# A change to a kernel

A Trainium2 kernel in raw Bass. Each change is traced through the code before it is run; then its result is given, and at the end why.

## The inputs

From the reference program:

~~~python
D_MODEL = 1024
BATCH = 1
SEQ = 512
DEPTH = 1
HEAD_DIM = 64
Q_BLOCK = 128
NSA_Q_HEADS = 8
NSA_KV_GROUPS = 2
NSA_HPG = NSA_Q_HEADS // NSA_KV_GROUPS
CMP_BLOCK = 32
CMP_STRIDE = 16
CMP_HIDDEN = 4 * HEAD_DIM
SLC_BLOCK = 64
N_SELECT = 16
N_LOCAL_FORCED = 2
WIN = 512
DIL_PATTERNS = ((128, 1), (512, 4), (2048, 16))
DIL_HPG = 4
DIL_HEADS = DIL_HPG * len(DIL_PATTERNS)
REL_BUCKETS = 32
REL_MAX_DIST = 2048
N_HEADS_TOTAL = NSA_Q_HEADS + DIL_HEADS
D_FF = 2816
EPS = 1e-6
NEG = -1e30
BIG = 1e30
NSA_Q_W = NSA_Q_HEADS * HEAD_DIM
NSA_KV_W = NSA_KV_GROUPS * HEAD_DIM
DIL_W = DIL_HEADS * HEAD_DIM
PROJ_WIDTHS = (NSA_Q_W, NSA_KV_W, NSA_KV_W, NSA_KV_W, NSA_KV_W, NSA_KV_W, NSA_KV_W,
               3 * NSA_Q_HEADS, DIL_W, DIL_W, DIL_W, D_MODEL, D_MODEL)
PROJ_WIDTH = sum(PROJ_WIDTHS)
BRANCH_A_W = NSA_Q_W
BRANCH_B_W = DIL_HPG * HEAD_DIM
kernel_name = "hybrid_nsa_dilated_macaron_block"
_drawn_inputs = setup_inputs
def setup_inputs(seed: int = 0) -> dict:
    key = jax.random.key(seed)
    ks = jax.random.split(key, 24)
    def w(k, shape, fan_in):
        return jax.random.normal(k, shape, jnp.float32) * fan_in ** -0.5
    def gain(k):
        return 1.0 + 0.05 * jax.random.normal(k, (DEPTH, D_MODEL), jnp.float32)
    L = DEPTH
    return {
        "x": jax.random.normal(ks[0], (BATCH, SEQ, D_MODEL), jnp.float32),
        "ffn1_norm_pre": gain(ks[1]),
        "ffn1_w_gu": w(ks[2], (L, D_MODEL, 2 * D_FF), D_MODEL),
        "ffn1_w_down": w(ks[3], (L, D_FF, D_MODEL), D_FF),
        "ffn1_norm_post": gain(ks[4]),
        "mix_norm_pre": gain(ks[5]),
        "w_in": w(ks[6], (L, D_MODEL, PROJ_WIDTH), D_MODEL),
        "cmp_pos_k": 0.1 * jax.random.normal(ks[7], (L, CMP_BLOCK, HEAD_DIM), jnp.float32),
        "cmp_w1_k": w(ks[8], (L, CMP_BLOCK * HEAD_DIM, CMP_HIDDEN), CMP_BLOCK * HEAD_DIM),
        "cmp_w2_k": w(ks[9], (L, CMP_HIDDEN, HEAD_DIM), CMP_HIDDEN),
        "cmp_pos_v": 0.1 * jax.random.normal(ks[10], (L, CMP_BLOCK, HEAD_DIM), jnp.float32),
        "cmp_w1_v": w(ks[11], (L, CMP_BLOCK * HEAD_DIM, CMP_HIDDEN), CMP_BLOCK * HEAD_DIM),
        "cmp_w2_v": w(ks[12], (L, CMP_HIDDEN, HEAD_DIM), CMP_HIDDEN),
        "w_branch_nsa": w(ks[13], (L, BRANCH_A_W, D_MODEL), BRANCH_A_W),
        "w_branch_dil": w(ks[14], (L, BRANCH_B_W, D_MODEL), BRANCH_B_W),
        "w_out": w(ks[15], (L, D_MODEL, D_MODEL), D_MODEL),
        "mix_norm_post": gain(ks[16]),
        "ffn2_norm_pre": gain(ks[17]),
        "ffn2_w_gu": w(ks[18], (L, D_MODEL, 2 * D_FF), D_MODEL),
        "ffn2_w_down": w(ks[19], (L, D_FF, D_MODEL), D_FF),
        "ffn2_norm_post": gain(ks[20]),
        "rel_bias": 0.1 * jax.random.normal(ks[21], (REL_BUCKETS, N_HEADS_TOTAL), jnp.float32),
    }
def setup_inputs(seed=0):
    import zlib
    import numpy as np
    out = dict(_drawn_inputs(seed))
    spreads = {}
    factors = {'cmp_pos_k': 5.941, 'ffn2_norm_post': 3.745}
    for name, (base, spread) in spreads.items():
        noise = np.random.default_rng([zlib.crc32(name.encode()), seed]).standard_normal(out[name].shape)
        drawn = base * np.exp(spread * noise) if base else spread * noise
        out[name] = __import__('jax').numpy.asarray(drawn.astype(out[name].dtype))
    for name, factor in factors.items():
        out[name] = (out[name] * factor).astype(out[name].dtype)
    return out
~~~

## The kernel

This version passes the check below. Parts that the changes do not touch are left out, as marked.

~~~python
import itertools
import math
import concourse.bass as bass
import numpy as np
from concourse import mybir
F32 = mybir.dt.float32
F32R = mybir.dt.float32r
ALU = mybir.AluOpType
ACT = mybir.ActivationFunctionType
AX_X = mybir.AxisListType.X
P = 128
S, D, F = 512, 1024, 2816
NT = S // P
KD = D // P
KF = F // P
HD = 64
# ... lines 17 to 25 left out
BIGGEST = 3e38
# ... lines 27 to 120 left out
def layer_kernel(nc, x, g1_pre, w1_gu, w1_down, g1_post, gm_pre, w_in, pos_k, cw1_k, cw2_k,
# ... lines 122 to 133 left out
    x_tok = at("x_tok", 0, [NT, D])
    xn_hi = at("xn_hi", 16 * K, [KD, S], F32R)
    xn_lo = at("xn_lo", 32 * K, [KD, S], F32R)
# ... lines 137 to 175 left out
    wg_raw = at("wg_raw", R + 68 * K, [KD, 24])
    wg = at("wg", R + 68 * K + 768, [KD, 48], F32R)
# ... lines 178 to 202 left out
    sig = at("sig", R + 16 * K, [2 * KD, S])
# ... lines 204 to 220 left out
    ident = small("ident", [P])
    stack = small("stack", [HD + 24])
    eps = small("eps", [1])
    gains = small("gains", [3, KD])
# ... lines 225 to 241 left out
    ps = nc.alloc_psum_tensor("ps", [P, 8, S], F32)
# ... lines 243 to 250 left out
    c_dram = nc.dram_tensor("dilated_weights", [S, 8], F32, kind="Internal").ap()
    sem = lambda name: nc.alloc_semaphore(name)
    raw_loaded = [sem("raw_loaded0"), sem("raw_loaded1")]
    hi_half, g1_loaded = sem("hi_half"), sem("g1_loaded")
    o_ready, w_half = sem("o_ready"), sem("w_half")
    g_scaled, up_scaled = sem("g_scaled"), sem("up_scaled")
    hi_ready, lo_ready, w_used = sem("hi_ready"), sem("lo_ready"), sem("w_used")
    x_loaded = [sem(f"x_loaded{q}") for q in range(4)]
    w0_loaded = [sem(f"w0_loaded{q}") for q in range(3)]
    w0_hi, w0_lo = sem("w0_hi"), sem("w0_lo")
    small_loaded, gains_loaded, x_sums = sem("small_loaded"), sem("gains_loaded"), sem("x_sums")
    consts, vec_filled, vec_stored = sem("consts"), sem("vec_filled"), sem("vec_stored")
    tab_negated, rows_stored = sem("tab_negated"), sem("rows_stored")
    xT_done = sem("xT_done")
    act_read, dve_read = sem("act_read"), sem("dve_read")
    h_ready, hhi_ready, hlo_ready = sem("h_ready"), sem("hhi_ready"), sem("hlo_ready")
    y_done, y_squared, y_sd_ready = sem("y_done"), sem("y_squared"), sem("y_sd_ready")
    y_rstd_ready, y_scaled, gain_loaded, y_half_ready = (
# ... lines 269 to 274 stand in the diff
    out_stored = sem("out_stored")
    biases_loaded, bias_n_loaded, cmp_loaded = sem("biases_loaded"), sem("bias_n_loaded"), sem("cmp_loaded")
    wg_loaded, wg_hi_ready, wg_lo_ready = sem("wg_loaded"), sem("wg_hi_ready"), sem("wg_lo_ready")
    gn_done, gates_ready = sem("gn_done"), sem("gates_ready")
    pairs_loaded, blk_ready, bhi_ready, blo_ready = [sem("pair_k_loaded"), sem("pair_v_loaded")], sem("blk_ready"), sem("bhi_ready"), sem("blo_ready")
    hid_ready, c2_done, kc_ready = sem("hid_ready"), sem("c2_done"), sem("kc_ready")
    stack_ready, gates_exp = sem("stack_ready"), sem("gates_exp")
    hidT_done, hidT_ready, g_row_ready, gT_done = sem("hidT_done"), sem("hidT_ready"), sem("g_row_ready"), sem("gT_done")
    s_done, s_biased, p_ready, pT_done, pT_ready, o_read = (
        sem("s_done"), sem("s_biased"), sem("p_ready"), sem("pT_done"), sem("pT_ready"), sem("o_read"))
    yc_ready = sem("yc_ready")
    branch_added = sem("branch_added")
    stats_stored, stats_loaded, e_in, e_ready, c_ready, c_stored, c_loaded = (
        sem("stats_stored"), sem("stats_loaded"), sem("e_in"), sem("e_ready"), sem("c_ready"), sem("c_stored"), sem("c_loaded"))
    w2_loaded = sem("w2_loaded")
    vdl_loaded = sem("vdl_loaded")
    v_stored, v_loaded = sem("v_stored"), sem("v_loaded")
    cT_gains = sem("gains_transposed")
# ... lines 293 to 313 left out
    xn = (xn_hi, xn_lo)
# ... lines 315 to 324 left out
    def weights_of(f, i, u, b):
# ... lines 326 to 330 left out
        if name[0] == "B":
            k0, c0 = (int(name[1]) - 1) * 4, (int(name[2]) - 1) * P
            return v[:, k0:k0 + 4, c0:c0 + P]
# ... lines 334 to 359 left out
    def paired_views(dst, c):
        out = []
        for h in range(2):
            to = dst[:, ring_slot(c), :].rearrange("p (k h g d) -> p k h g d", h=2, g=2, d=HD)[:, :, h]
            of = ring_raw[:, c % 2, :].rearrange("p (k g h d) -> p k g h d", h=2, g=2, d=HD)[:, :, :, h]
            out.append((to, of))
# ... lines 366 to 372 left out
    X_BANKS = ((2, 3, 4, 5, 6, 7, 2, 3), (0, 1, 4, 5, 6, 7, 0, 1), (2, 3, 4, 5, 6, 7, 2, 3))
    def xlo_event(r, m):
        return xlo_ready, KD * r + m + 1
    def b_event(m):
        return (b_done, m + 1) if m < KD - 1 else (w_used, BDIL + 1)
# ... lines 378 to 393 left out
    def wait_pT_free(engine, u):
        if 2 <= u < N0 + 2:
            engine.wait_ge(pv_done, u - 1)
        elif u >= N0 + 4:
            engine.wait_ge(pv_done, u - 3)
    block = nc.Block()
    with block:
        @block.sync
        def _(sp):
            def load_x(q):
                cols = slice(q * 256, q * 256 + 256)
                sp.dma_start(x_tok[:, :, cols], x[:, cols].rearrange("(t p) c -> p t c", p=P)).then_inc(x_loaded[q], 16)
            def load(i, c, first, second):
                if not (isinstance(i, int) and 2 * i + c < 2):
                    sp.wait_ge(lo_ready, 2 * i + (c - 1))
                for dst, src in (first, second):
# ... lines 410 to 421 left out
            def load_cols(n, w, c0):
                v = view(n, 256)
                src = by_k(w[:, c0:c0 + 256])
                load(0, n, (v[:, 0:4, :], src[:, 0:4, :]), (v[:, 4:8, :], src[:, 4:8, :]))
            def load_two(n, w, c0, c1):
                v = view(n, 256)
                load(0, n, (v[:, :, 0:P], by_k(w[:, c0:c0 + P])), (v[:, :, P:256], by_k(w[:, c1:c1 + P])))
# ... lines 429 to 481 left out
            for j in range(2 * NT):
                t, cols = j // 2, slice(j % 2 * S, j % 2 * S + S)
                sp.wait_ge(*((o_ready, j + 1) if t < NT - 1 else (o_last, j % 2 + 1)))
                sp.dma_start(out[t * P:t * P + P, cols], x_tok[:, t, cols]).then_inc(out_stored, 16)
            sp.wait_ge(out_stored, 16 * 2 * NT)
        @block.gpsimd
        def _(pool):
            pool.memset(ident[:, :], 0.0).then_inc(consts, 1)
# ... lines 490 to 492 left out
            pool.affine_select(out=ident[:, :], in_=ident[:, :], compare_op=ALU.not_equal, fill=1.0,
# ... lines 494 to 497 left out
            pool.tensor_tensor(stack[:, 0:HD], ident[:, 0:HD], ident[:, HD:P], ALU.add).then_inc(stack_ready, 1)
            pool.tensor_tensor(stack[0:48, HD:HD + 24], ident[0:48, 0:24], ident[0:48, 24:48], ALU.add).then_inc(stack_ready, 1)
# ... lines 500 to 505 left out
            def add_x(p):
                for j in range(2 * (NT - 1)):
                    t, cols = j // 2, slice(j % 2 * S, j % 2 * S + S)
                    pool.wait_ge(z_ready, 2 * (NT - 1) * p + j + 1)
                    pool.tensor_tensor(x_tok[:, t, cols], y_gained[:, t % 2, cols], x_tok[:, t, cols],
                                       ALU.add).then_inc(x_new if p < 2 else o_ready, 1)
# ... lines 512 to 517 left out
            pool.tensor_scalar(neg_tab[0:20, :], tab[0:20, :], -1.0, None, ALU.mult).then_inc(tab_negated, 1)
# ... lines 519 to 582 left out
            for g in range(3):
                for r in range(4):
                    c = e_n[:, 0, r, :] if g == 0 else c_p[:, r, g - 1, :]
                    pool.tensor_tensor(o_dil[:, g, r, :, :], o_dil[:, g, r, :, :],
                                       c.unsqueeze(2).broadcast_to([P, SLOTS, HD]), ALU.mult).then_inc(odil_scaled, 1)
# ... lines 588 to 597 left out
        def _(act):
            def hi(i, c, paired=False):
# ... lines 600 to 602 left out
                for dst, src in paired_views(ring_hi, c) if paired else [(ring_hi[:, ring_slot(c), :], ring_raw[:, c % 2, :])]:
                    e = act.activation(dst, src, ACT.Copy)
                e.then_inc(hi_ready, 1)
            def hi_half_of(n, h, paired=False):
                if paired:
                    dst, src = paired_views(ring_hi, n)[h]
                else:
                    half = slice(h * (W // 2), (h + 1) * (W // 2))
                    dst, src = ring_hi[:, ring_slot(n), half], ring_raw[:, n % 2, half]
                act.activation(dst, src, ACT.Copy).then_inc(hi_ready if h else hi_half, 1)
            def hi_halves(n, paired=False):
                act.wait_ge(raw_loaded[n % 2], 32 * (n // 2 + 1))
                act.wait_ge(w_used, n - 1)
                for h in range(2):
                    hi_half_of(n, h, paired)
            def root():
                act.activation(sd[:, :], x_ss[:, :], ACT.Sqrt, scale=1.0 / D, bias=eps[:, :]).then_inc(sd_ready, 1)
            def warm_root():
# ... lines 621 to 628 stand in the diff
                    if r == 0:
                        for q in range(4):
                            act.wait_ge(x_loaded[q], 16)
                    if t >= 2:
                        act.wait_ge(x_sums, NT * r + t - 1)
                    act.activation(squares[:, t % 2, :], x_tok[:, t, :], ACT.Square, accum_out=x_ss[:, t:t + 1]).then_inc(x_sums, 1)
                act.wait_ge(x_sums, NT * (r + 1))
            def take_y(p):
                spread = 1.0 if p == 1 else 4.0
                for j in range(2 * NT):
                    t = j // 2
                    act.wait_ge(*y_event(p, j))
                    if j >= 2:
                        act.wait_ge(y_squared, 2 * NT * p + j - 1)
                    act.activation(squares[:, 0, j % 2 * S:j % 2 * S + S], ps[:, j, :], ACT.Square,
                                   accum_out=y_ss[:, j:j + 1]).then_inc(y_squared, 1)
                    if j % 2:
                        act.wait_ge(y_squared, 2 * NT * p + j + 1)
                        act.wait_ge(y_half_ready, NT * p + t + 1)
                        act.activation(y_sd[:, t:t + 1], y_ss[:, j:j + 1], ACT.Sqrt, scale=spread / D,
                                       bias=y_half[:, t:t + 1]).then_inc(y_sd_ready, 1)
            def ffn(base, f, p):
# ... lines 651 to 654 left out
                def hi_mixed(b):
                    if b in (X11, X12):
                        act.wait_ge(x_normed, 4 * f + (3 if b == X11 else 4))
                    elif b != X22:
# ... lines 659 to 661 left out
                    act.activation(x_hi[b][:, :, :], x_source(b), ACT.Copy).then_inc(sx_hi, 1)
                def hi_block(i, u, b):
# ... lines 664 to 668 left out
                    act.activation(by_tile(block_at(0, f, b)), weights_of(f, i, u, b), ACT.Copy).then_inc(
# ... lines 670 to 674 left out
                def hi_h(n):
                    act.wait_ge(h_ready, UP * f + 2 * n + 2)
                    act.wait_ge(w_used, base + CLASSIC if n < 4 else first_down + n - 3)
                    act.activation(h_hi[:, n % 4, :], hT[:, 2 * n * S:2 * (n + 1) * S], ACT.Copy).then_inc(hhi_ready, 1)
                def seed(i, u):
# ... lines 680 to 683 left out
                    act.activation(y, x, ACT.Copy).then_inc(y_seeded, 1)
                def mixed(i, u, ahead=7, extra={}):
# ... lines 686 to 693 left out
                    act.activation(z_part[:, :], z, ACT.Copy).then_inc(z_taken, 1)
# ... lines 695 to 698 left out
                    act.activation(t_part[:, :], y, ACT.Copy).then_inc(t_taken, 1)
# ... lines 700 to 761 left out
            for i, g in enumerate((g1_pre, gm_pre, g2_pre)):
                act.dma_start(gains_row[i * KD:i * KD + KD, :], g.rearrange("(m p) -> m p", p=P)).then_inc(gains_loaded if i else g1_loaded, 16)
            for i, pos in enumerate((pos_k, pos_v)):
                act.dma_start(gains_row[3 * KD + 16 * i:3 * KD + 16 * i + 16, :],
# ... lines 766 to 768 left out
            def hi_first(q):
                act.wait_ge(w0_loaded[q] if q < 3 else raw_loaded[0], 32)
                quarter = slice(q * S, q * S + S)
                act.activation(ring_hi[:, ring_slot(0), quarter], ring_raw[:, 0, quarter], ACT.Copy).then_inc(w0_hi if q < 3 else hi_ready, 1)
# ... lines 773 to 780 left out
            for h in range(2):
                half = slice(h * (W // 2), (h + 1) * (W // 2))
                act.activation(ring_hi[:, ring_slot(1), half], ring_raw[:, 1, half], ACT.Copy).then_inc(hi_ready if h else w0_hi, 1)
# ... lines 784 to 786 left out
            for m in range(KD):
# ... lines 788 to 793 left out
            for i in range(NPROJ):
# ... lines 795 to 797 left out
                elif i:
                    hi(0, n + 2)
                if i == 1:
                    act.wait_ge(wg_loaded, 16)
                    act.activation(wg[:, :, 0:24], wg_raw[:, :, :], ACT.Copy).then_inc(wg_hi_ready, 1)
                if i in (6, 8):
                    act.wait_ge(blk_ready, 2 if i == 6 else 4)
                    act.activation((kb if i == 6 else vb)[:, :, 0:64], blk[:, :, :], ACT.Copy).then_inc(bhi_ready, 1)
            for step, (kind, i) in enumerate(MIX_ENDS):
                act.wait_ge(w_used, MIX + step + 1)
                if (kind, i) in (("c", 1), ("c", 3)):
                    act.activation(hid_row[:, i // 2, :, :].rearrange("p c j -> p (c j)"), ps[:, 4 + i // 2, 0:256],
                                   ACT.Copy).then_inc(hid_ready, 1)
# ... lines 811 to 815 left out
                if kind == "v" and i % 2:
                    for t in ((0, 1), (2, 3))[i // 2]:
                        e = act.activation(v_of(i, t), ps[:, V_BANK[i // 2][t], :], ACT.Copy, scale=rstd[:, t:t + 1])
# ... lines 819 to 830 left out
            def exps(u):
# ... lines 832 to 834 left out
                elif u >= N0 + 4:
# ... lines 836 to 838 left out
                if NDU <= u < N0:
                    act.activation(p_sb[:, u % 2, 0:256], s_sb[:, u % 2, 0:256], ACT.Exp, scale=-1.0).then_inc(p_ready, 1)
                    return
                c0 = 0
                for row in ALL[u]:
                    c1 = c0 + P * len(row[3])
                    least, den = stats_of(u)(row)
                    e = act.activation(p_of(u)[:, c0:c1], s_sb[:, u % 2, c0:c1], ACT.Exp, bias=least,
                                       scale=-1.0, accum_out=den)
                    c0 = c1
                e.then_inc(p_ready, 1)
            def take_second_pT(u):
                act.wait_ge(pT_done, u + 1)
                wait_pT_free(act, u)
                act.activation(pT_of(u), ps[:, 4 + u % 2, :], ACT.Copy).then_inc(pTb_ready, 1)
            def take_cmp_pT(u):
                act.wait_ge(pT_done, u + 1)
                wait_pT_free(act, u)
                act.activation(pT_of(u)[:, 0:256], ps[:, 4 + u % 2, 0:256], ACT.Copy).then_inc(pTc_ready, 1)
            def take_oT(j, b):
# ... lines 859 to 861 left out
                act.activation(oT_sb[:, b, :], ps[:, 6 + b, :], ACT.Copy).then_inc(oT_ready, 1)
            def take_o(u):
# ... lines 864 to 866 left out
                act.activation(o_dil[:, j // SLOTS, r0:r0 + rows, j % SLOTS, :],
                               heads2(ps[:, 6 + u % 2, 0:HD * rows]), ACT.Copy).then_inc(o_read, 1)
            for u in range(NU + 8):
# ... lines 870 to 879 left out
                if u == 1:
                    act.wait_ge(c2_done, 1)
                    for g in range(NSA_G):
                        rows = slice(g * HD, g * HD + HD)
                        act.activation(kc_pad[rows, g, :], ps[rows, 6, 256 + g * CPAD:256 + g * CPAD + CPAD], ACT.Copy)
                    for h in range(HPG):
                        rows = slice(h * CPAD, (h + 1) * CPAD)
                        e = act.activation(vc_diag[rows, :, h * HD:h * HD + HD], heads2(ps[rows, 6, 3 * P:4 * P]), ACT.Copy)
                    e.then_inc(kc_ready, 1)
                if u == 2:
                    act.wait_ge(gn_done, 1)
                    act.wait_ge(v_stored, 16)
                    act.activation(gates_row[0:48, :], ps[0:48, 7, :], ACT.Copy).then_inc(g_row_ready, 1)
                if u == 8:
                    act.wait_ge(gn_scaled, 1)
                    every = gates[:, :, :, :].rearrange("p t h b -> p (t h b)")
                    act.activation(every, every, ACT.Exp, scale=-1.0).then_inc(gates_exp, 1)
# ... lines 897 to 900 left out
                if u == N0 + 12:
                    act.wait_ge(e_in, 1)
                    act.activation(e_n[:, :, :, :], e_n[:, :, :, :], ACT.Exp, scale=-1.0).then_inc(e_ready, 1)
            hi(0, GATE + 2)
            for i in range(NGATE):
# ... lines 906 to 911 left out
                if i == 4:
                    for c in range(2):
                        act.wait_ge(yd_summed, 3 * (c + 1))
                        act.activation(yd_hi[:, c, :], yd[:, c, :], ACT.Copy).then_inc(ydhi_ready, 1)
                if i == 6:
                    for c in range(4):
                        act.wait_ge(ynT_done, c + 1)
                        act.activation(yn_hi[:, c, :], ps[:, 4 + c, :], ACT.Copy).then_inc(ynhi_ready, 1)
            hi(0, BDIL + 2)
            for i in range(2):
                for m in range(4 * i, 4 * i + 4):
                    act.wait_ge(merged, m + 1)
                    act.activation(xn_hi[:, m, :], mrg[:, m % 2, 1, :], ACT.Copy).then_inc(mhi_ready, 1)
# ... lines 925 to 930 left out
            for m in range(KD):
# ... lines 932 to 937 left out
        def _(dve):
# ... lines 939 to 943 left out
            def lo(i, c, paired=False):
# ... lines 945 to 948 left out
                    whole, rounded = paired_views(ring_lo, c), [dst for dst, _ in paired_views(ring_hi, c)]
                for (dst, src), r in zip(whole, rounded):
                    e = dve.tensor_tensor(dst, src, f32(r), ALU.subtract)
                e.then_inc(lo_ready, 1)
            def lo_half_of(n, h, count, paired=False):
                dve.wait_ge(*((hi_ready, n + 1) if h else (hi_half, count)))
                if paired:
                    (dst, src), r = paired_views(ring_lo, n)[h], paired_views(ring_hi, n)[h][0]
                else:
                    half = slice(h * (W // 2), (h + 1) * (W // 2))
                    dst, src, r = ring_lo[:, ring_slot(n), half], ring_raw[:, n % 2, half], ring_hi[:, ring_slot(n), half]
                return dve.tensor_tensor(dst, src, f32(r), ALU.subtract)
            def lo_halves(n, count, paired=False):
                lo_half_of(n, 0, count, paired).then_inc(w_half, 1)
                lo_half_of(n, 1, count, paired).then_inc(lo_ready, 1)
            def invert(i):
                dve.wait_ge(sd_ready, i + 1)
# ... lines 966 to 974 stand in the diff
                def half(t):
                    dve.wait_ge(y_squared, 2 * NT * p + 2 * t + 1)
                    dve.tensor_scalar(y_half[:, t:t + 1], y_ss[:, 2 * t:2 * t + 1], spread / D, least, ALU.mult,
                                      ALU.add).then_inc(y_half_ready, 1)
                def invert_y(t):
                    dve.wait_ge(y_sd_ready, NT * p + t + 1)
                    dve.reciprocal(y_rstd[:, t:t + 1], y_sd[:, t:t + 1]).then_inc(y_rstd_ready, 1)
                    dve.wait_ge(y_rstd_ready, NT * p + t + 1)
                def free(t):
                    if t >= 2:
                        dve.wait_ge(x_new if p < 2 else o_ready, (2 * (NT - 1) * p if p < 2 else 0) + 2 * (t - 1))
                for t in range(NT - 1):
                    half(t)
                    invert_y(t)
                    free(t)
                    for c in range(2):
                        cols = slice(c * S, c * S + S)
                        dve.scalar_tensor_tensor(out=y_gained[:, t % 2, cols], in0=ps[:, 2 * t + c, :], scalar=y_rstd[:, t:t + 1],
                                                 in1=gain_rows[:, cols], op0=ALU.mult, op1=ALU.mult).then_inc(z_ready, 1)
                t = NT - 1
                half(t)
                free(t)
                for c in range(2):
                    cols = slice(c * S, c * S + S)
                    dve.wait_ge(y_squared, 2 * NT * p + 2 * t + c + 1)
                    dve.tensor_tensor(y_gained[:, t % 2, cols], ps[:, 2 * t + c, :], gain_rows[:, cols], ALU.mult).then_inc(y_scaled, 1)
                invert_y(t)
                for c0, c1 in ((0, 256), (256, S), (S, D)) if p < 2 else ((0, S), (S, D)):
# ... lines 1003 to 1008 stand in the diff
                    slot = (base + n) % 2
                    dve.wait_ge(w_used, base + n + 1)
                    dve.tensor_tensor(silu_g[:, n % 2, :], ps[:, 2 * slot, :], rb[:, :], ALU.mult).then_inc(g_scaled, 1)
                    dve.tensor_tensor(h_f32[:, n % 2, :], ps[:, 2 * slot + 1, :], rb[:, :], ALU.mult).then_inc(up_scaled, 1)
                def gate(n):
                    dve.wait_ge(act_read, (0, PAIR_FFN2)[f] + n + 1)
                    dve.wait_ge(up_scaled, CLASSIC * f + n + 1)
                    dve.tensor_tensor(hT[:, n * S:n * S + S], silu_g[:, n % 2, :], h_f32[:, n % 2, :], ALU.mult).then_inc(h_ready, 1)
                def up(n):
                    scale(n)
                    gate(n)
                X_ALL = ((x_21[:, :, :], 0, 256), (x_22[:, :, :], 4, 256), (x_sum[X11][:, :, :], 0, 0), (x_sum[X12][:, :, :], 4, 0))
                def join_x(j):
                    dst, k0, t0 = X_ALL[j]
                    dve.wait_ge(*xlo_event(p, KD - 1))
                    dve.tensor_tensor(dst, f32(xn_hi[:, k0:k0 + 4, t0:t0 + 256]), f32(xn_lo[:, k0:k0 + 4, t0:t0 + 256]),
                                      ALU.add).then_inc(x_joined, 1)
                def norm_x(j):
                    ap, _, t0 = X_ALL[j]
                    dve.wait_ge(x_joined, 4 * f + j + 1)
                    dve.tensor_tensor(ap, ap, rb[:, t0:t0 + 256].unsqueeze(1).broadcast_to([P, 4, 256]),
                                      ALU.mult).then_inc(x_normed, 1)
                def mix_x(which):
                    dve.wait_ge(x_normed, 4 * f + 4)
                    x11, x12, s1, s2, s3 = [x_sum[b][:, :, :] for b in (X11, X12, S1, S2, S3)]
                    if which == 0:
                        dve.tensor_tensor(s1, x_21[:, :, :], x_22[:, :, :], ALU.add).then_inc(x_mixed, 1)
                        dve.tensor_tensor(s3, x11, x_21[:, :, :], ALU.subtract).then_inc(x_mixed, 1)
                    else:
                        dve.wait_ge(x_mixed, 4 * f + 2)
                        dve.tensor_tensor(s2, s1, x11, ALU.subtract).then_inc(x_mixed, 1)
                        dve.wait_ge(x_mixed, 4 * f + 3)
                        dve.tensor_tensor(x_21[:, :, :], x12, s2, ALU.subtract).then_inc(x_mixed, 1)
                def lo_mixed(b):
                    dve.wait_ge(sx_hi, 7 * f + X_ORDER.index(b) + 1)
                    dve.tensor_tensor(x_lo[b][:, :, :], x_source(b), f32(x_hi[b][:, :, :]), ALU.subtract).then_inc(sx_lo, 1)
                def lo_block(i, u, b):
# ... lines 1046 to 1049 left out
                    dve.tensor_tensor(by_tile(block_at(1, f, b)), weights_of(f, i, u, b), f32(by_tile(block_at(0, f, b))),
                                      ALU.subtract).then_inc(blk_lo[b] if b < 6 else lo_ready, 1)
                def mix_weights(i, u):
                    b11, b12, _, b22 = [ring_raw[:, u % 2, :].rearrange("p (k c) -> p k c", c=256)[:, k0:k0 + 4, c0:c0 + P]
                                        for k0 in (0, 4) for c0 in (0, P)]
# ... lines 1055 to 1059 left out
                    dve.tensor_tensor(t1, b12, b11, ALU.subtract).then_inc(t_ready[T1], 1)
                    dve.tensor_tensor(t3, b22, b12, ALU.subtract).then_inc(t_ready[T3], 1)
# ... lines 1062 to 1064 left out
                def mix_last(i, u):
                    b21 = ring_raw[:, u % 2, :].rearrange("p (k c) -> p k c", c=256)[:, 4:8, 0:P]
                    dve.wait_ge(t_ready[T2], of_step(f, i, u))
                    dve.tensor_tensor(weights_of(f, i, u, T4), b21, weights_of(f, i, u, T2), ALU.subtract).then_inc(t_ready[T4], 1)
                def lo_h(n):
                    dve.wait_ge(hhi_ready, DOWN * f + n + 1)
                    both = slice(2 * n * S, 2 * (n + 1) * S)
                    dve.tensor_tensor(hT_lo[:, both], hT[:, both], f32(h_hi[:, n % 4, :]), ALU.subtract).then_inc(hlo_ready, 1)
                def mixed(i, u, ahead=7, extra={}):
# ... lines 1074 to 1104 left out
                    dve.tensor_tensor(hT[:, at_j], silu_g[:, v, :], h_f32[:, v, :], ALU.mult).then_inc(h_ready, 1)
# ... lines 1106 to 1142 left out
                scale(CLASSIC - 1)
# ... lines 1144 to 1167 left out
            dve.tensor_copy(gains[:, 0, :], ps[:, 5, 0:KD]).then_inc(gains_ready, 1)
            dve.wait_ge(gains_ready, 1)
            def lo_first(q):
                dve.wait_ge(*((w0_hi, q + 1) if q < 3 else (hi_ready, 1)))
                quarter = slice(q * S, q * S + S)
                dve.tensor_tensor(ring_lo[:, ring_slot(0), quarter], ring_raw[:, 0, quarter], f32(ring_hi[:, ring_slot(0), quarter]),
                                  ALU.subtract).then_inc(w0_lo if q < 3 else lo_ready, 1)
            for q in range(4):
                lo_x(0, 2 * q)
                lo_first(q)
                lo_x(0, 2 * q + 1)
            for h in range(2):
                dve.wait_ge(*((hi_ready, 2) if h else (w0_hi, 4)))
                half = slice(h * (W // 2), (h + 1) * (W // 2))
                dve.tensor_tensor(ring_lo[:, ring_slot(1), half], ring_raw[:, 1, half], f32(ring_hi[:, ring_slot(1), half]),
                                  ALU.subtract).then_inc(lo_ready if h else w0_lo, 1)
            dve.wait_ge(cT_gains, 2)
            dve.tensor_copy(gains[:, 1:3, :].rearrange("p a b -> p (a b)"), ps[:, 6, KD:3 * KD])
            chain(dve.tensor_copy(posT[:, :, :].rearrange("p a b -> p (a b)"), ps[:, 6, 3 * KD:3 * KD + 32]))
# ... lines 1187 to 1193 stand in the diff
            lo(0, PROJ + 2)
            dve.wait_ge(*xlo_event(1, KD - 1))
            chain(dve.memset(vc_diag[:, :, :], 0.0))
            chain(dve.memset(kc_pad[:, :, :], 0.0))
            invert(1)
            chain(dve.tensor_copy(rb[:, :], ps[:, 7, :]))
            def take(dst, n, scale, strided):
                for c in range(2):
                    to, of, by = dst[:, c, :], ps[:, 2 * (n % 2) + c, :], rb[:, :]
                    if strided:
                        to = to.rearrange("p (r l) -> p l r", r=4)
                        of, by = of.rearrange("p (l r) -> p l r", r=4), by.rearrange("p (l r) -> p l r", r=4)
                    e = dve.scalar_tensor_tensor(out=to, in0=of, scalar=scale, in1=by, op0=ALU.mult, op1=ALU.mult)
                e.then_inc(dve_read, 1)
            def blocks(i, pair):
                dve.wait_ge(pairs_loaded[i], 64)
                if i == 0:
# ... lines 1211 to 1222 left out
            for i in range(NPROJ):
# ... lines 1224 to 1229 left out
                elif i < 4:
                    take(kv4[:, 2 * (i - 2):2 * (i - 2) + 2, :], n, 1.0, False)
                elif i < 7:
# ... lines 1233 to 1237 left out
                if i == 1:
                    dve.wait_ge(wg_hi_ready, 1)
                    dve.tensor_tensor(wg[:, :, 24:48], wg_raw[:, :, :], f32(wg[:, :, 0:24]), ALU.subtract).then_inc(wg_lo_ready, 1)
                if i in (5, 7):
                    blocks((i - 5) // 2, pair_k if i == 5 else pair_v)
                if i in (6, 8):
                    b = kb if i == 6 else vb
                    dve.wait_ge(bhi_ready, (i - 4) // 2)
                    dve.tensor_tensor(b[:, :, 64:P], blk[:, :, :], f32(b[:, :, 0:64]), ALU.subtract).then_inc(blo_ready, 1)
            for step, (kind, i) in enumerate(MIX_ENDS):
# ... lines 1248 to 1250 left out
                if kind == "v" and i % 2:
                    for t in ((2, 3), (0, 1))[i // 2]:
                        e = dve.tensor_scalar(v_of(i, t), ps[:, V_BANK[i // 2][t], :], rstd[:, t:t + 1], None, ALU.mult)
# ... lines 1254 to 1261 left out
            def add_bias(u):
# ... lines 1263 to 1265 left out
                if NDU <= u < N0:
# ... lines 1267 to 1269 left out
                    dve.tensor_tensor(s_sb[:, u % 2, 0:256].rearrange("p (g h n) -> p h g n", g=NSA_G, n=CPAD),
                                      sc.rearrange("p (h g n) -> p h g n", g=NSA_G, n=CPAD),
                                      nm_c[:, t % 2, :].rearrange("p (h g) -> p h g", g=NSA_G).unsqueeze(3)
                                      .broadcast_to([P, HPG, NSA_G, CPAD]), ALU.subtract).then_inc(s_biased, 1)
                    return
                c0 = 0
                for row in ALL[u]:
                    c1 = c0 + P * len(row[3])
                    least, _ = stats_of(u)(row)
                    e = dve.tensor_tensor_reduce(out=s_sb[:, u % 2, c0:c1], in0=ps[:, u % 4, c0:c1], in1=bias_of(row),
                                                 scale=1.0, scalar=BIGGEST, op0=ALU.add, op1=ALU.min, accum_out=least)
                    c0 = c1
                e.then_inc(s_biased, 1)
            def take_pT(u):
# ... lines 1284 to 1286 left out
                if u == 4:
                    dve.tensor_tensor(gates[:, :, :, :].rearrange("p t h b -> p t (h b)"),
                                      ps[:, 4 + u % 2, w:w + NT * 24].rearrange("p (t c) -> p t c", t=NT),
                                      rstd[:, :].unsqueeze(2).broadcast_to([P, NT, 24]), ALU.mult).then_inc(gn_scaled, 1)
# ... lines 1291 to 1298 left out
            def cmp_factors(t):
# ... lines 1300 to 1303 left out
                chain(dve.tensor_tensor(f_c[:, t, :], f_c[:, t, :], gates[:, t, :, 0], ALU.mult))
                if t == 0:
                    chain(dve.tensor_scalar(f_c[:, t, :], f_c[:, t, :], valid[:, :], None, ALU.mult))
            def cmp_out(t):
                dve.wait_ge(pv_done, NDU + t + 1)
                dve.tensor_tensor(y_nsa[:, t, :, :], heads2(ps[:, 6 + t % 2, :]), spread_head(f_c[:, t, :], HD),
                                  ALU.mult).then_inc(yc_ready, 1)
            def take_branch(j, b):
# ... lines 1312 to 1316 left out
                chain(dve.tensor_tensor(f2, f2, gates[:, :, j::HPG, 1 + b], ALU.mult))
                if j:
                    dve.wait_ge(branch_added, 2 * (j - 1) + b + 1)
                dve.tensor_tensor(heads2(o_tmp[:, b, :]), heads2(ps[:, 6 + b, :]),
                                  f.unsqueeze(2).broadcast_to([P, 8, HD]), ALU.mult).then_inc(o_nsa_read, 1)
            def dil_weights():
# ... lines 1323 to 1326 left out
                for g in range(3):
                    e = dve.tensor_tensor(e_n[:, g, :, :], st(g, 0), w_n[:, :, :], ALU.subtract)
                e.then_inc(e_in, 1)
            def dil_norm():
                st = lambda g, k: st_0[:, :, k, :] if g == 0 else st_n[:, :, 2 * (g - 1) + k, :]
                dve.wait_ge(e_ready, 1)
                chain(dve.tensor_tensor(w_n[:, :, :], e_n[:, 0, :, :], st(0, 1), ALU.mult))
                for g in (1, 2):
                    chain(dve.tensor_tensor(st(g, 1), e_n[:, g, :, :], st(g, 1), ALU.mult))
                    chain(dve.tensor_tensor(w_n[:, :, :], w_n[:, :, :], st(g, 1), ALU.add))
                chain(dve.reciprocal(w_n[:, :, :], w_n[:, :, :]))
                for g in (1, 2):
                    dve.tensor_tensor(c_n[:, :, g - 1, :], e_n[:, g, :, :], w_n[:, :, :], ALU.mult)
                dve.tensor_tensor(e_n[:, 0, :, :], e_n[:, 0, :, :], w_n[:, :, :], ALU.mult).then_inc(c_ready, 1)
# ... lines 1341 to 1360 left out
            def scale_gate(i):
                dve.wait_ge(w_used, GATE + i + 1)
                for c in range(2):
                    e = dve.tensor_tensor(sig[:, 2 * i + c, :], ps[:, 2 * (i % 2) + c, :], rb[:, :], ALU.mult)
# ... lines 1365 to 1386 left out
            for i in range(NGATE):
# ... lines 1388 to 1406 left out
                if i == 4:
                    for c in range(2):
                        dve.wait_ge(ydhi_ready, c + 1)
                        dve.tensor_tensor(yd_lo[:, c, :], yd[:, c, :], f32(yd_hi[:, c, :]), ALU.subtract).then_inc(ydlo_ready, 1)
                if i == 6:
                    for c in range(4):
                        dve.wait_ge(ynhi_ready, c + 1)
                        dve.tensor_tensor(yn_lo[:, c, :], ps[:, 4 + c, :], f32(yn_hi[:, c, :]), ALU.subtract).then_inc(ynlo_ready, 1)
            for m in range(KD):
# ... lines 1416 to 1418 left out
                dve.wait_ge(*b_event(m))
                dve.tensor_tensor(sig[:, KD + m, :], sig[:, KD + m, :], ps[:, 4 + m % 4, :], ALU.mult).then_inc(b_gated, 1)
            lo(0, BDIL + 2)
            for m in range(KD):
                dve.wait_ge(*a_event(m))
                if m == 0:
                    dve.wait_ge(b_gated, KD)
                dve.tensor_tensor(mrg[:, m % 2, 0, :], sig[:, m, :], ps[:, m % 4, :], ALU.mult).then_inc(a_gated, 1)
                dve.wait_ge(a_gated, m + 1)
                dve.tensor_tensor(mrg[:, m % 2, 1, :], mrg[:, m % 2, 0, :], sig[:, KD + m, :], ALU.add).then_inc(merged, 1)
                for done in ([m - 1] if m else []) + ([m] if m == KD - 1 else []):
                    dve.wait_ge(mhi_ready, done + 1)
                    dve.tensor_tensor(xn_lo[:, done, :], mrg[:, done % 2, 1, :], f32(xn_hi[:, done, :]),
                                      ALU.subtract).then_inc(mlo_ready, 1)
                if m % 4 == 3:
                    lo(0, BNSA + m // 4 + 2)
            lo(0, OUT + 2)
# ... lines 1436 to 1442 stand in the diff
            ffn(FFN2, 1, 2)
        @block.tensor
        def _(pe):
            def part(kind, slot, k0, width):
                return ring[kind][:, slot, k0:k0 + width]
            def cols_step(slot, norm=None, between={}, pair=None, quarters={}):
                for k in range(KD):
                    if k in between:
                        between[k]()
                    if norm is not None:
                        pe.wait_ge(*xlo_event(norm, k))
                    if k in quarters:
                        pe.wait_ge(*quarters[k])
                    for c in range(2):
                        for i, (a, b) in enumerate(MODES):
                            e = pe.matmul(ps[:, 2 * (slot if pair is None else pair) + c, :], part(a, slot, k * 256 + c * P, P), xn[b][:, k, :],
                                          start=(k == 0 and i == 0), stop=(k == KD - 1 and i == 2))
                e.then_inc(w_used, 1)
            def keep_warm(n, bank):
                for _ in range(n):
                    pe.matmul(ps[:, bank, 0:P], ident[:, :], ident[:, :], start=True, stop=True)
            def spread_rstd(i, bank):
                pe.wait_ge(rstd_ready, i + 1)
                for t in range(NT):
                    e = pe.matmul(ps[:, bank, t * P:t * P + P], rstd[:, t:t + 1].broadcast_to([P, P]), ident[:, :],
                                  start=True, stop=True)
                e.then_inc(rb_ready, 1)
            def transpose_gains():
                pe.wait_ge(gains_loaded, 64)
# ... lines 1472 to 1480 stand in the diff
                    if m == 3:
# ... lines 1482 to 1494 stand in the diff
                for m in range(2):
                    transpose_x(r, m, range(2))
                pe.wait_ge(z_ready, tiles01 + 2)
                for m in range(2, 4):
                    transpose_x(r, m, range(2))
                pe.wait_ge(x_new, tiles01 + 1)
                for m in range(4):
# ... lines 1502 to 1512 stand in the diff
                        pe.wait_ge(lo_ready, base + n + 1)
                    if n >= 2:
                        pe.wait_ge(up_scaled, CLASSIC * f + n - 1)
                    norm, between, quarters = None, {}, {}
                    if n == 0:
                        norm = p
                        between = transpose_rest(p) if p else {1: lambda: first_x(4), 2: lambda: first_x(5),
                                                               3: lambda: first_x(6), 4: lambda: first_x(7), 6: transpose_gains}
                        quarters = {} if p else {0: (w0_lo, 1), 2: (w0_lo, 2), 4: (w0_lo, 3), 6: (lo_ready, 1)}
                    elif n == 1:
                        between = {6: lambda: spread_rstd(p, 7)} if p else {4: lambda: spread_rstd(0, 7)}
                        quarters = {} if p else {0: (w0_lo, 4), 4: (lo_ready, 2)}
                    cols_step(ring_slot(base + n), norm, between, (base + n) % 2, quarters)
                def product(i, u, b, last=False):
                    starting = isinstance(i, int) and 2 * i + u == 0
                    starts = isinstance(i, int) and 2 * i + u < 2
                    x, y, z = CORNERS[u % 2]
# ... lines 1530 to 1601 left out
            pe.transpose(ps[:, 5, 0:KD], gains_row[0:KD, :], ident[0:KD, 0:KD]).then_inc(cT_gains, 1)
# ... lines 1603 to 1684 left out
            def operands(row):
# ... lines 1686 to 1692 left out
                else:
# ... lines 1694 to 1697 left out
                    c0 = (kind == "w") * P + g * HD
                    v = [v_all[:, x, c0 - before:c0 + HD + after] for x in keys]
                return q, k, v
            def scores(u):
                if u >= 4:
                    pe.wait_ge(s_biased, u - 2)
                if NDU <= u < N0:
                    for t in (u - NDU, u - NDU + 1):
# ... lines 1706 to 1708 left out
                        for g in range(NSA_G):
                            pe.matmul(by_group[:, g], bias_cT[:, g, tokens], ident[:, :], start=(g == 0), stop=False,
# ... lines 1711 to 1716 left out
                c0 = 0
                for i in range(len(ALL[u])):
                    c1 = c0 + P * len(ALL[u][i][3])
                    for half in range(2):
                        q, k, _ = operands(ALL[u + half][i])
                        e = pe.matmul(ps[:, (u + half) % 4, c0:c1], q, k, start=True, stop=True)
                        if i == len(ALL[u]) - 1:
                            e.then_inc(s_done, 1)
                    c0 = c1
            def transposes(u):
# ... lines 1727 to 1730 left out
                for x in range(n):
                    e = pe.transpose(ps[:, 4 + u % 2, x * P:x * P + P], p_of(u)[:, x * P:x * P + P], ident[:, :])
# ... lines 1733 to 1790 left out
            def turn_back(j, b):
                pe.wait_ge(oT_ready, 2 * j + b + 1)
                for t in range(NT):
                    e = pe.transpose(ps[:, 6 + b, t * P:t * P + P], oT_sb[:, b, t * P:t * P + P], ident[:, :])
# ... lines 1795 to 1804 left out
            def small_gates(ks):
                for k in ks:
                    pe.matmul(ps[0:48, 7, :], wg[:, k, :], xn_hi[:, k, :], start=(k == 0), stop=False, skip_group_check=True)
                    e = pe.matmul(ps[0:24, 7, :], wg[:, k, 0:24], xn_lo[:, k, :], start=False, stop=(k == KD - 1),
                                  skip_group_check=True)
                if KD - 1 in ks:
# ... lines 1811 to 1820 left out
            small_gates(range(3, KD))
# ... lines 1822 to 1855 left out
            for c in range(2):
                for g in range(3):
# ... lines 1858 to 1861 left out
                    for r in range(4):
                        e = pe.transpose(ps[:, 4 + (3 * c + g) % 4, r * P:r * P + P],
                                         o_dil[:, g, r, 2 * c:2 * c + 2, :].rearrange("p a b -> p (a b)"), ident[:, :])
# ... lines 1865 to 1869 left out
            for c in range(4):
                for t in range(NT):
                    e = pe.transpose(ps[:, 4 + c, t * P:t * P + P],
                                     y_nsa[:, t, 2 * c:2 * c + 2, :].rearrange("p a b -> p (a b)"), ident[:, :])
# ... lines 1874 to 1880 left out
            for m in range(KD):
# ... lines 1882 to 1887 left out
                e.then_inc(b_done if m < KD - 1 else w_used, 1)
            pe.wait_ge(act_read, PAIR_FFN2)
            for m in range(KD):
# ... lines 1891 to 1900 left out
            pe.wait_ge(b_gated, KD)
            for i in range(4):
# ... lines 1903 to 1905 left out
                for t in (2, 3, 0, 1) if i == 0 else range(NT):
                    if i == 0 and t == 0:
                        pe.wait_ge(a_gated, KD)
                    for c in range(2):
                        for kk in range(2):
                            k = 2 * i + kk
                            for q, (a, b) in enumerate(MODES):
                                e = pe.matmul(ps[:, 2 * t + c, :], xn[b][:, k, t * P:t * P + P], part(a, ring_slot(n), kk * D + c * S, S),
                                              start=(k == 0 and q == 0), stop=(k == KD - 1 and q == 2), skip_group_check=True)
# ... lines 1915 to 1938 left out
~~~

## The check

Each version is built for the chip and then run in the instruction-level simulator with its race detector on. The run must end, and the outputs must be finite and agree with the reference within bounds. A version can fail by a data race, a semaphore race, a deadlock, NaN or inf, wrong values, a read of memory that it has not written, or a refusal by the build. The simulator fills memory that was never written with NaN and refuses most reads of bytes that still belong to an earlier tile. The race detector takes semaphore waits and drains, with what follows from them, as order. Queue order serves between TensorE's matmuls and transposes, except in the row-tile case below; on another engine it does not order a compute instruction's write after an earlier compute instruction's read, whatever the distance. It also counts as data races, when nothing orders them, two engines on one PSUM bank and 32-partition quadrant, reads included; two matmuls from different row tiles of one tiling mode into one bank and quadrant; and two Pool instructions in which different Q7 cores both read or both write the same 16 partitions, the cores being counted from each operand's start partition. A wait on an engine's compute instruction covers its earlier compute instructions. Most reads of SBUF or PSUM bytes last written under another tensor's name are refused, padding included.

## Change 1, to the kernel above

~~~diff
--- before.py
+++ after.py
@@ -269,6 +269,7 @@
         sem("y_rstd_ready"), sem("y_scaled"), sem("gain_loaded"), sem("y_half_ready"))
     sd_ready, rstd_ready, rb_ready = sem("sd_ready"), sem("rstd_ready"), sem("rb_ready")
     x_new, x_last = sem("x_new"), sem("x_last")
+    xT_part, x0_hi = sem("xT_part"), sem("x0_hi")
     o_last, z_ready = sem("o_last"), sem("z_ready")
     xhi_ready, xlo_ready, gates_scaled, gn_scaled = (
         sem("xhi_ready"), sem("xlo_ready"), sem("gates_scaled"), sem("gn_scaled"))
@@ -621,8 +622,14 @@
                 act.wait_ge(consts, 5)
                 act.activation(warm[:, :], eps[:, :], ACT.Sqrt, scale=1.0 / D, bias=eps[:, :])
             def hi_x(r, m):
+                c0 = 0
+                if r and m == 0:
+                    c0 = (NT - 1) * P
+                    act.wait_ge(xT_part, r)
+                    act.activation(xn_hi[:, m, 0:c0], ps[:, X_BANKS[r][m], 0:c0], ACT.Copy,
+                                   scale=gains[:, r, m:m + 1]).then_inc(x0_hi, 1)
                 act.wait_ge(xT_done, KD * r + m + 1)
-                act.activation(xn_hi[:, m, :], ps[:, X_BANKS[r][m], :], ACT.Copy,
+                act.activation(xn_hi[:, m, c0:S], ps[:, X_BANKS[r][5], 0:P] if c0 else ps[:, X_BANKS[r][m], :], ACT.Copy,
                                scale=gains[:, r, m:m + 1]).then_inc(xhi_ready, 1)
             def square_x(r):
                 for t in range(NT):
@@ -966,9 +973,15 @@
                 dve.reciprocal(rstd[:, :], sd[:, :]).then_inc(rstd_ready, 1)
                 dve.wait_ge(rb_ready, i + 1)
             def lo_x(r, m):
+                c0 = 0
+                if r and m == 0:
+                    c0 = (NT - 1) * P
+                    dve.wait_ge(x0_hi, r)
+                    dve.scalar_tensor_tensor(out=xn_lo[:, m, 0:c0], in0=ps[:, X_BANKS[r][m], 0:c0], scalar=gains[:, r, m:m + 1],
+                                             in1=f32(xn_hi[:, m, 0:c0]), op0=ALU.mult, op1=ALU.subtract)
                 dve.wait_ge(xhi_ready, KD * r + m + 1)
-                dve.scalar_tensor_tensor(out=xn_lo[:, m, :], in0=ps[:, X_BANKS[r][m], :], scalar=gains[:, r, m:m + 1],
-                                         in1=f32(xn_hi[:, m, :]), op0=ALU.mult, op1=ALU.subtract).then_inc(xlo_ready, 1)
+                dve.scalar_tensor_tensor(out=xn_lo[:, m, c0:S], in0=ps[:, X_BANKS[r][5], 0:P] if c0 else ps[:, X_BANKS[r][m], :], scalar=gains[:, r, m:m + 1],
+                                         in1=f32(xn_hi[:, m, c0:S]), op0=ALU.mult, op1=ALU.subtract).then_inc(xlo_ready, 1)
             def add_y(p):
                 dve.wait_ge(gain_loaded, 16 * (p + 1))
                 spread, least = (1.0, EPS) if p == 1 else (4.0, 4 * EPS)
@@ -1003,6 +1016,8 @@
                     dve.wait_ge(y_scaled, 2 * p + c0 // S + 1)
                     dve.scalar_tensor_tensor(out=x_tok[:, t, c0:c1], in0=y_gained[:, t % 2, c0:c1], scalar=y_rstd[:, t:t + 1],
                                              in1=x_tok[:, t, c0:c1], op0=ALU.mult, op1=ALU.add).then_inc(x_last if p < 2 else o_last, 1)
+                    if p < 2 and c0 < S:
+                        lo_x(p + 1, c0 // 256)
             def ffn(base, f, p):
                 first_down = base + UP
                 def scale(n):
@@ -1187,7 +1202,7 @@
             dve.wait_ge(sd_ready, 1)
             dve.reciprocal(rstd[:, :], sd[:, :]).then_inc(rstd_ready, 1)
             ffn(FFN1, 0, 0)
-            for m in range(KD):
+            for m in range(2, KD):
                 lo_x(1, m)
                 if m == 3:
                     lo(0, PROJ + 1, paired=True)
@@ -1436,7 +1451,7 @@
             lo(0, OUT + 3)
             lo_halves(FFN2, 3 + 2 * NV)
             add_y(1)
-            for m in range(KD):
+            for m in range(2, KD):
                 lo_x(2, m)
                 if m == 3:
                     lo(0, FFN2 + 1)
@@ -1472,9 +1487,12 @@
                 pe.transpose(ps[:, 6, 0:56], gains_row[0:56, :], ident[0:56, 0:56]).then_inc(cT_gains, 1)
             def transpose_x(r, m, tiles=range(NT)):
                 for t in tiles:
-                    e = pe.transpose(ps[:, X_BANKS[r][m], t * P:t * P + P], x_tok[:, t, m * P:m * P + P], ident[:, :])
+                    to = ps[:, X_BANKS[r][5], 0:P] if r and m == 0 and t == NT - 1 else ps[:, X_BANKS[r][m], t * P:t * P + P]
+                    e = pe.transpose(to, x_tok[:, t, m * P:m * P + P], ident[:, :])
                 if NT - 1 in tiles:
                     e.then_inc(xT_done, 1)
+                elif m == 0 and NT - 2 in tiles:
+                    e.then_inc(xT_part, 1)
             def first_x(*ms):
                 for m in ms:
                     pe.wait_ge(x_loaded[m // 2], 16)
@@ -1482,13 +1500,13 @@
                         pe.wait_ge(gains_ready, 1)
                     transpose_x(0, m)
             def transpose_rest(r):
-                def second(m):
+                def last_tile(*ms):
                     def of():
-                        pe.wait_ge(x_new, 2 * (NT - 1) * r)
-                        pe.wait_ge(x_last, 3 * r)
-                        transpose_x(r, m, range(2 if m < 6 else 0, NT))
+                        pe.wait_ge(x_last, 3 * (r - 1) + 1 + min(ms[0] // 2, 2))
+                        for m in ms:
+                            transpose_x(r, m, range(NT - 1, NT))
                     return of
-                return {1: second(4), 2: second(5), 4: second(6), 5: second(7)}
+                return {1: last_tile(2, 3), 2: last_tile(4), 3: lambda: transpose_x(r, 5), 4: lambda: transpose_x(r, 6), 5: lambda: transpose_x(r, 7)}
             def renew_x(r):
                 tiles01 = 2 * (NT - 1) * (r - 1) + 4
                 pe.wait_ge(x_new, tiles01)
@@ -1502,11 +1520,12 @@
                     transpose_x(r, m, range(2, 3))
                 pe.wait_ge(y_scaled, 2 * r)
                 pe.wait_ge(y_squared, 2 * NT * r)
-                for m in range(4, 6):
-                    transpose_x(r, m, range(2))
-                for m in range(4):
-                    pe.wait_ge(x_last, 3 * (r - 1) + 1 + m // 2)
-                    transpose_x(r, m, range(3, NT))
+                transpose_x(r, 4, range(2))
+                pe.wait_ge(x_last, 3 * (r - 1) + 1)
+                for m in range(2):
+                    transpose_x(r, m, range(NT - 1, NT))
+                pe.wait_ge(x_new, tiles01 + 2)
+                transpose_x(r, 4, range(2, NT - 1))
             def ffn(base, f, p):
                 def up(n):
                     if p or n > 1:
~~~

### Trace

**Step 1, the hunks in order.**
- Semaphores: `xT_part` and `x0_hi` are added.
- `hi_x`: for r > 0 and m = 0 it splits. Columns 0:384 are read from bank `X_BANKS[r][0]` after `xT_part`, and columns 384:512 from bank `X_BANKS[r][5]`, columns 0:128, after `xT_done`.
- `lo_x`: the same split, its first part gated by `x0_hi`.
- `add_y`: after chunks c0 = 0 and 256 of tile 3, it calls `lo_x(p + 1, 0)` and `lo_x(p + 1, 1)`.
- Both DVE loops now start at m = 2.
- `transpose_x`: tile 3 of m = 0 goes to bank `X_BANKS[r][5]`. `xT_part` rises at tile 2 of m = 0.
- `transpose_rest`: keys are now 1 to 5, and waits sit only in keys 1 and 2.
- `renew_x`: m = 4 gets tiles 0, 1 and 2. m = 0 and 1 get tile 3. m = 5 leaves.

**Step 2, counts of `xT_done` and `xT_part`.** `hi_x` waits for `KD * r + m + 1`, so m must finish in order. For r = 1, `renew_x` finishes m = 0 and 1 (9, 10). Key 1 finishes 2 and 3 (11, 12), key 2 finishes 4 (13), and keys 3, 4 and 5 finish 5, 6 and 7 (14 to 16). The order holds, and r = 2 gives 17 to 24. For m = 0, `range(2)` contains neither 2 nor 3 and `range(2, 3)` contains 2, so `xT_part` rises once. The r = 0 calls use all tiles and take the first branch. Values 1 and 2 match `act.wait_ge(xT_part, r)`. Only ACT raises `x0_hi`, once per r, and DVE waits r. No count can be met by another engine's increment.

**Step 3, does PE transpose `x_tok` before it is new?** `tiles01` is 4 at r = 1 and 10 at r = 2. Pool raises `x_new` in order t0c0, t0c1, t1c0, t1c1, t2c0, t2c1. The wait for `tiles01 + 1` covers tile 2, columns 0:512, hence m 0 to 3. The new wait for `tiles01 + 2` precedes `transpose_x(r, 4, range(2, NT - 1))`, and later covers m 5 to 7 on tiles 0 to 2. For tile 3, `x_last >= 3(r-1)+1` covers columns 0:256 (m 0, 1). `last_tile(2, 3)` adds min(1,2) = 1, giving +2, which covers 256:512. `last_tile(4)` gives +3, the whole tile. Keys 3 to 5 follow on the same queue. The removed waits `2 * (NT - 1) * r` and `3 * r` are thus still met at equal values.

**Step 4, can PE overwrite bank 7 while m = 0 is still read there?** `X_BANKS[1][5]` and `X_BANKS[2][5]` are both 7. Before the write, `y_scaled >= 2 * r` and `y_squared >= 2 * NT * r` end the DVE and ACT reads of y tile 3 in banks 6 and 7. The next printed writer is `transpose_x(r, 5)` at key 3. `cols_step` runs `between[k]` and then waits on `xlo_event(norm, k)`, so at k = 3 the waits for k = 0, 1 and 2 have passed. `xlo_ready >= KD * r + 1` comes from the second `lo_x` part, which reads bank 7 and itself follows `xhi_ready`. Both readers are finished.

**Step 5, the other banks.** After `xT_part` at r = 1, ACT and then DVE read bank 0. PE meanwhile writes banks 1, 4, 5 (tile 2 of m 1 to 3), 6 (m = 4), 7 and 1 (tile 3). None is bank 0, which explains the detour of tile 3. At r = 2 the read bank is 2 and the writes go to 3, 4, 5, 6, 7, 3. Could ACT and DVE meet in one bank? DVE reads bank 0 only after `x0_hi`, when ACT moves to bank 7. DVE enters bank 7 only after `xhi_ready`, when ACT moves to m = 1. The Trainium skill counts read against read in one bank and quadrant as a collision, so this separation matters. Key 4 (m = 6) returns to bank 0 or 2 after `xlo` of k = 0. Key 5 (m = 7) returns to bank 1 or 3 after k = 1. A wait on DVE's later part covers its earlier part.

**Step 6, DVE moved waits: is there a cycle?** DVE at p = 0 raises `x_last` to 1, then waits `x0_hi >= 1` and `xhi_ready >= 9`. ACT needs `xT_part` and `xT_done >= 9`. PE needs `x_new >= 5`, `y_scaled >= 2`, `y_squared >= 8` and `x_last >= 1`. All come from work before this point: Pool's `z_ready` values are complete, and the `y_scaled` increments precede `invert_y(3)`. DVE then does chunk 256:512, reaches `x_last` 2, and waits `xhi_ready >= 10`. That needs m = 1, already transposed in `renew_x` with `x_last >= 1`. Chunk 512:1024 follows, `x_last` 3. PE's wait for `x_new >= 6` after m = 1 depends only on Pool.

Does ACT put something ahead of `hi_x(r, 0)` that needs a later DVE step? `square_x(r)` for r > 0 has no wait for new `x_tok`, so it must rely on the earlier `hi_x` waits and stand after them. The exact lines around ACT's `for m in range(KD)` are left out. A ring conversion there for `PROJ + 1` or `FFN2 + 1` needs a load gated by the weight step two earlier. For FFN2 the printed `lo_halves(FFN2, ...)` precedes `add_y(1)`. The printed code shows no cycle.

**Step 7, write after read on `xn_hi` and `xn_lo`.** ACT now writes `xn_hi[:, 0, 0:384]` at `xT_part`, earlier than before. Earlier PE readers are matmuls, which the Trainium skill (TensorE) says complete in program order, so the wait on a later transpose covers them. DVE readers of the old contents, such as `join_x` and the `mlo_ready` subtraction, finished before PE used their results. `xn_lo` is written by DVE after `x0_hi`, which inherits this order. Could `y_gained`, still read by chunks 2 and 3, lie under `xn_lo`? Its address is left out, but at p = 1 `y_gained` is filled as soon as tile 0 is finished, while PE may still read `xn_lo` for tile 3. An overlap with the part that PE still reads there would already be a race.

**Step 8, coverage and legality.** m = 0 fills 0:384 and 384:512 of both planes. m = 1 takes the `c0 = 0` path. The loops from 2 complete KD values without a repeat, and `xlo_ready` stays in order. `lo_x` is called for c0 // 256 = 0 and 1 only, with p < 2. Shapes are 384 against 384 and 128 against 128. Each DVE instruction has one PSUM tensor input. Transposed columns 0:128 of bank 7 are the ones read. `f32` of a slice is used as elsewhere.

**Step 9, neighbours at keys.** FFN2 uses `transpose_rest(p)` unmodified. The first projection's `cols_step` call is left out, so whether another action shares key 3 or uses bank 7, such as `small_gates`, cannot be read. `spread_rstd(p, 7)` in FFN2 runs at n = 1, after every k of n = 0 was consumed.

**Step 10, weighing.** No fault was found. The riskiest new access is the m = 0 last tile in bank 7, later overwritten by m = 5. It is closed by `pe.wait_ge(*xlo_event(norm, k))` at k = 0. The residue is the hidden projection call and the hidden ACT order, where a deadlock or a bank race could lie. The forecast is a pass.

Verdict before the run: it passes the check (chance of passing: 85 in 100).

### Result

The version passed the check. It also gave the right result on a Trainium2 chip.

## Why change 1 passed

A near version failed with a data race:

~~~text
PsumBankConflict: PSUM bank conflict (core 0): PE WRITE(ps) and the earlier DVE READ(ps) both use PSUM bank 0, partitions 0-31, and nothing orders them: the earlier instruction is DVE instruction #327 and engine PE is only synchronized with DVE instructions through #326.
[cut]
~~~

From that version to this one:

~~~diff
--- before.py
+++ after.py
@@ -630,5 +630,5 @@
                                    scale=gains[:, r, m:m + 1]).then_inc(x0_hi, 1)
                 act.wait_ge(xT_done, KD * r + m + 1)
-                act.activation(xn_hi[:, m, c0:S], ps[:, X_BANKS[r][m], c0:S], ACT.Copy,
+                act.activation(xn_hi[:, m, c0:S], ps[:, X_BANKS[r][5], 0:P] if c0 else ps[:, X_BANKS[r][m], :], ACT.Copy,
                                scale=gains[:, r, m:m + 1]).then_inc(xhi_ready, 1)
             def square_x(r):
@@ -981,5 +981,5 @@
                                              in1=f32(xn_hi[:, m, 0:c0]), op0=ALU.mult, op1=ALU.subtract)
                 dve.wait_ge(xhi_ready, KD * r + m + 1)
-                dve.scalar_tensor_tensor(out=xn_lo[:, m, c0:S], in0=ps[:, X_BANKS[r][m], c0:S], scalar=gains[:, r, m:m + 1],
+                dve.scalar_tensor_tensor(out=xn_lo[:, m, c0:S], in0=ps[:, X_BANKS[r][5], 0:P] if c0 else ps[:, X_BANKS[r][m], :], scalar=gains[:, r, m:m + 1],
                                          in1=f32(xn_hi[:, m, c0:S]), op0=ALU.mult, op1=ALU.subtract).then_inc(xlo_ready, 1)
             def add_y(p):
@@ -1488,5 +1488,6 @@
             def transpose_x(r, m, tiles=range(NT)):
                 for t in tiles:
-                    e = pe.transpose(ps[:, X_BANKS[r][m], t * P:t * P + P], x_tok[:, t, m * P:m * P + P], ident[:, :])
+                    to = ps[:, X_BANKS[r][5], 0:P] if r and m == 0 and t == NT - 1 else ps[:, X_BANKS[r][m], t * P:t * P + P]
+                    e = pe.transpose(to, x_tok[:, t, m * P:m * P + P], ident[:, :])
                 if NT - 1 in tiles:
                     e.then_inc(xT_done, 1)
@@ -1506,5 +1507,5 @@
                             transpose_x(r, m, range(NT - 1, NT))
                     return of
-                return {1: last_tile(2, 3), 2: last_tile(4, 5), 4: lambda: transpose_x(r, 6), 5: lambda: transpose_x(r, 7)}
+                return {1: last_tile(2, 3), 2: last_tile(4), 3: lambda: transpose_x(r, 5), 4: lambda: transpose_x(r, 6), 5: lambda: transpose_x(r, 7)}
             def renew_x(r):
                 tiles01 = 2 * (NT - 1) * (r - 1) + 4
@@ -1520,12 +1521,10 @@
                 pe.wait_ge(y_scaled, 2 * r)
                 pe.wait_ge(y_squared, 2 * NT * r)
-                for m in range(4, 6):
-                    transpose_x(r, m, range(2))
+                transpose_x(r, 4, range(2))
                 pe.wait_ge(x_last, 3 * (r - 1) + 1)
                 for m in range(2):
                     transpose_x(r, m, range(NT - 1, NT))
                 pe.wait_ge(x_new, tiles01 + 2)
-                for m in range(4, 6):
-                    transpose_x(r, m, range(2, NT - 1))
+                transpose_x(r, 4, range(2, NT - 1))
             def ffn(base, f, p):
                 def up(n):
~~~

Tile 3 of m = 0 is the delicate write. DVE's first `lo_x` part reads `ps[:, X_BANKS[r][m], 0:c0]` straight after the `x_last` increment. That part raises no semaphore. PE waits only for `pe.wait_ge(x_last, 3 * (r - 1) + 1)` before writing tile 3.

The near version sent that tile to columns 384:512 of the same bank, bank 0 at r = 1. Its message names "PE WRITE(ps) and the earlier DVE READ(ps)" on bank 0, with PE synchronized only through #326. Likely #326 is the chunk that raises `x_last` and #327 the first part. Disjoint columns do not help: by the PSUM page and the check, two engines on one bank and quadrant need an order.

The passing version writes `X_BANKS[r][5]`, bank 7 for r = 1 and 2, through the `to =` line. `y_scaled` and `y_squared` free bank 7 first. To keep it free, m = 5 moved whole to key 3. By then `pe.wait_ge(*xlo_event(norm, k))` at k = 0 has covered both `lo_x` parts, since a wait on an engine's compute instruction covers its earlier compute instructions. The same wait protects bank 0 or 2 before m = 6 at key 4. DVE meets ACT in neither bank, because `x0_hi` and `xhi_ready` separate them.

The trace in hindsight. Steps 4 and 5 decided it: tile 3 avoids the bank under DVE's read, and bank 7 is freed before m = 5. In step 6 "depends only on Pool" is false: `add_x` waits on `z_ready`, which DVE raises. All six increments of that pass stand before its first `x_last`, so no cycle follows. The other recounted numbers hold. Step 7 guessed at the address of `y_gained`. Steps 6 and 9 left the ACT order and the first projection call open on left-out lines. The pass settles these doubts for the check: no deadlock and no reported race. The separate chip run gave the right result, which shows no wrong value there.

To carry over. When a read of a PSUM bank is split so that part of it starts early, check that every later TensorE write into that bank and quadrant waits on an increment at or after the early read, even when the columns are disjoint.
